# Hybrid layer: long convolutions, dilated attention, merge and gated feed-forward

A Trainium2 kernel in Tile, and a series of changes to it. Each change is traced through the code, then its result is given.

The kernel builds one layer over 2304 tokens in two requests, 256 and 2048 long. `mixers` traces input projections, filter generation, modulation vectors, Hyena convolutions and three dilations of attention; `weave` interleaves these Python generators by rate, and `output_ffn` then merges the branches and runs the feed-forward part. TensorE multiplies float32 data, much of it split into a rounded part and a remainder, ScalarE and VectorE evacuate PSUM and split, GpSimd works on SBUF operands, and DMA queues move tiles to and from DRAM. Pools are stacked from the left and right ends of on-chip memory, and Tile derives the semaphores and slot releases from the order in which the code accesses each tile. A read is ordered after a write only if the code has already issued that write.

## The inputs

The reference program's inputs, by name, type and shape:

~~~text
x_prompt: float32 [1, 256, 1024]
x_sample: float32 [1, 2048, 1024]
c_prompt: float32 [1, 1024]
c_sample: float32 [1, 1024]
ada_w: float32 [1, 1024, 6144]
ada_b: float32 [1, 6144]
norm1_g: float32 [1, 1024]
w_in: float32 [1, 1024, 3072]
hy_short_w: float32 [1, 3, 1536]
hy_short_b: float32 [1, 1536]
hy_pos_w1: float32 [1, 33, 64]
hy_pos_b1: float32 [1, 64]
hy_sin_freq: float32 [1, 2, 64]
hy_pos_w2: float32 [1, 64, 64]
hy_pos_b2: float32 [1, 64]
hy_pos_w3: float32 [1, 64, 2048]
hy_decay: float32 [1, 2, 2, 512]
hy_skip: float32 [1, 2, 512]
hy_out_g: float32 [1, 512]
attn_out_g: float32 [1, 512]
w_out: float32 [1, 1024, 1024]
norm2_g: float32 [1, 1024]
ffn_w_gate: float32 [1, 1024, 2816]
ffn_w_up: float32 [1, 1024, 2816]
ffn_conv_w: float32 [1, 3, 2816]
ffn_conv_b: float32 [1, 2816]
ffn_w_down: float32 [1, 2816, 1024]
final_g: float32 [1024]
~~~

## The kernel

This version passes the check below. Parts that the changes do not touch are left out, as marked.

~~~python
import math
from contextlib import ExitStack
import numpy as np
import concourse.bass as bass
import concourse.tile as tile
from concourse import mybir
from concourse.masks import make_identity
from concourse._compat import with_exitstack
F32 = mybir.dt.float32
F32R = mybir.dt.float32r
AF = mybir.ActivationFunctionType
ALU = mybir.AluOpType
AX = mybir.AxisListType
PSUM = bass.MemoryType.PSUM
DRAM = bass.MemoryType.DRAM
P = 128
D = 1024
NT = 2304
LP, LS = 256, 2048
C = 512
NF = 22
EPS = 1e-6
REQ = ((0, LP), (LP, LS))
DILS = (1, 4, 16)
def _round12(x):
    x = np.ascontiguousarray(x, dtype=np.float32)
    b = x.view(np.uint32).astype(np.uint64)
    b = (b + 0x7FF + ((b >> 12) & 1)) & 0xFFFFF000
    return b.astype(np.uint32).view(np.float32)
def _hilo(x):
    x = np.asarray(x, dtype=np.float32)
    hi = _round12(x)
    return np.stack([hi, _round12(x - hi)])
def _dft(L):
    N = 2 * L
# ... lines 36 to 90 left out
def _features():
    def order(L):
        nh = L // 128
        return _feat(L).reshape(64, 2, nh, 33).transpose(2, 1, 0, 3).reshape(L, 33)
    fp, fs = order(LP), order(LS)
    halves = [np.concatenate([fp[h * 128:(h + 1) * 128], fs[h * 1024:(h + 1) * 1024]]) for h in range(2)]
    return np.ascontiguousarray(np.transpose(np.stack(halves), (2, 0, 1)))
def _slopes():
    return np.array([2.0 ** (-(h + 1)) for h in range(8)], np.float32)
def _attn_bias():
    s = _slopes()[:, None, None]
    def mk(rel, ok, dil):
        b = s * (np.abs(rel) * dil).astype(np.float32)[None]
        return np.where(ok[None], b, np.float32(1e30)).astype(np.float32)
# ... lines 105 to 116 left out
    def cols(v):
        return np.ascontiguousarray(v.reshape(-1, P).T)
# ... lines 119 to 155 left out
class Hybrid:
    def __init__(self, tc, a, y):
        self.tc, self.nc, self.a, self.y = tc, tc.nc, a, y
    def pool(self, st, name, bufs=1, space=None, side=None):
        kw = {} if space is None else {"space": space}
        if space is not DRAM:
            kw["reuse_waits"] = "tile"
        if side is not None:
            kw["side"] = side
        return st.enter_context(self.tc.tile_pool(name=name, bufs=bufs, **kw))
    def sub(self, eng, lo, x, hi):
        eng.tensor_tensor(out=lo, in0=x, in1=hi.bitcast(F32), op=ALU.subtract)
    def mm3(self, out, wh, wl, xh, xl, first, last):
        mm = self.nc.tensor.matmul
        mm(out, wh, xh, start=first, stop=False)
        mm(out, wh, xl, start=False, stop=False)
        mm(out, wl, xh, start=False, stop=last)
    def setup(self, st):
# ... lines 174 to 176 left out
        self.ident = cp.tile([P, P], F32, name="ident")
        make_identity(nc, self.ident)
        self.ones = cp.tile([P, P], F32, name="ones")
        nc.vector.memset(self.ones, 1.0)
        self.eps = cp.tile([P, 1], F32, name="eps")
        nc.vector.memset(self.eps, EPS)
        def ld(name, shape):
            t = cp.tile(shape, F32, name="c_" + name)
            nc.sync.dma_start(out=t, in_=a[name])
            return t
# ... lines 187 to 192 left out
        self.mod = cp.tile([P, 6, 8, 2], F32, name="mod")
        self.ga = cp.tile([P, 2, 8, 2], F32, name="ga")
        d = self.dr
        self.tok = {k: d.tile([NT, C], F32, name="d_" + k) for k in ("hv", "x1", "x2", "av", "hy")}
        self.qT = d.tile([C, NT], F32, name="d_qT")
        self.kT = d.tile([C, NT], F32, name="d_kT")
        self.Od = [d.tile([NT, 4, 132], F32, name=f"d_O{b}") for b in range(3)]
        self.rnc = [[d.tile([1, C], F32, name=f"d_rnc{r}{o}") for o in range(2)] for r in range(2)]
        self.x1T = d.tile([P, 8, 2, NT // 2], F32, name="d_x1T")
        self.opT = d.tile([P, 7, 4, NT // 2], F32, name="d_opT")
    def weave(self, streams, until=None):
        live = [x for x in streams if x[0] is not None]
        while live:
            x = min(live, key=lambda y: (y[2] + 0.5) / y[1])
            x[2] += 1
            try:
                next(x[0])
            except StopIteration:
                g, x[0] = x[0], None
                live.remove(x)
                if until is not None and g is until:
                    return
# ... lines 215 to 223 left out
    def ada_tensor(self, pool, psp):
        nc = self.nc
        ps = [psp.tile([P, 512], F32, tag=t, name="adaps", bufs=2) for t in ("ps", "ps", "pf")]
        for j in range(8):
            raw = pool.tile([P, 1536], F32, tag="ada", name="ada", bufs=4)
# ... lines 229 to 232 left out
        row = pool.tile([2, 1536], F32, tag="adar", name="adar", bufs=1)
        for c in range(3):
            nc.scalar.copy(row[:, 512 * c:512 * c + 512], ps[c][0:2])
        pt = psp.tile([P, 512], F32, tag="pf", name="adat", bufs=2)
# ... lines 237 to 241 left out
    def ada_rows(self, pool):
        nc = self.nc
        t = pool.tile([P, 2, 1024], F32, name="crows")
        nc.scalar.dma_start(out=t, in_=self.a["c_rows"].rearrange("r n -> (r n)").partition_broadcast(P))
        nc.scalar.activation(t, t, AF.Silu)
        return t
    def ada_vector(self, s, pool, rows, bufs, ms=range(8)):
        nc = self.nc
        for m in ms:
            raw = pool.tile([P, 1024], F32, tag="adat", name="adat", bufs=bufs)
            nc.sync.dma_start(out=raw, in_=self.a["ada_t"][s, m])
            junk = pool.tile([P, 1024], F32, tag="adaj", name="adaj", bufs=1)
# ... lines 254 to 257 left out
    def sin_layer(self, wp, ps, n, b, sf, out, tagp):
        nc = self.nc
        v = nc.vector
        u = wp.tile([P, 384], F32, tag="su", name=tagp + "u", bufs=2)[:, :n]
        k = wp.tile([P, 384], F32, tag="sk", name=tagp + "k", bufs=2)[:, :n]
# ... lines 263 to 274 left out
    def filters(self, psp):
        nc, a = self.nc, self.a
        self.fA = [[self.dr.tile([P, L // 64, C], F32, name=f"d_fA{r}{o}") for o in range(2)]
                   for r, (_, L) in enumerate(REQ)]
        with ExitStack() as st:
            hp = self.pool(st, "f_h", side="left")
            Hh = hp.tile([P, NT], F32R, name="Hh")
            Hl = hp.tile([P, NT], F32R, name="Hl")
            with ExitStack() as s2:
                wp = self.pool(s2, "f_mlp", side="left")
                w1 = wp.tile([33, 64], F32, name="w1")
                w2 = wp.tile([P, 64], F32, name="w2")
                pb = wp.tile([P, 4], F32, name="pb")
                ft = wp.tile([33, 2, 1152], F32, name="ft")
# ... lines 289 to 292 left out
                for q in range(3):
                    cs = slice(384 * q, 384 * q + 384)
                    h1, h2 = (wp.tile([P, 384], F32, tag=t, name=t, bufs=2) for t in ("h1", "h2"))
                    hh, hl = (wp.tile([P, 384], F32R, tag=t, name=t, bufs=2) for t in ("hh", "hl"))
                    ps = psp.tile([P, 512], F32, tag="pf", name="mlp1", bufs=2)
# ... lines 298 to 300 left out
                    ps = psp.tile([P, 512], F32, tag="pf", name="mlp2", bufs=2)
# ... lines 302 to 324 left out
            for r in range(2):
                f1.append(cp.tile([P, 2, 2, P], F32R, name=f"fkt{r}"))
                nc.gpsimd.dma_start(out=f1[r], in_=a[f"f1_{r}"][:, 1:3])
                tn.append(cp.tile([P, REQ[r][1] // 128], F32, name=f"tn{r}"))
                nc.sync.dma_start(out=tn[r], in_=a[f"tn_{r}"])
            for o in range(2):
                ab = fp.tile([P, 1024], F32, tag="absd", name="absd")
                w3s = fp.tile([P, 1024], F32R, tag="W3s", name="W3s")
                oc = slice(1024 * o, 1024 * o + 1024)
                nc.sync.dma_start(out=ab, in_=a["decay"][oc].partition_broadcast(P))
                for d in range(2):
                    w3 = fp.tile([P, C], F32, tag="w3", name="w3")
# ... lines 337 to 347 left out
    def filter_unit(self, r, o, cp, wp, psp, hsl, w3s, ab, f1, tn):
# ... lines 349 to 352 left out
        A = self.fA[r][o]
        def step1(n2, F):
            hi = wp.tile([P, C], F32R, tag="fhi", name="fhi", bufs=3)
            lo = wp.tile([P, C], F32R, tag="flo", name="flo", bufs=3)
            nc.scalar.copy(hi, F)
            self.sub(nc.gpsimd, lo, F, hi)
            ps = psp.tile([P, 512], F32, tag="pf", name="fs1", bufs=2)
            w = f1[:, 1 if n2 == 0 else 0]
            self.mm3(ps, w[:, 0], w[:, 1], hi, lo, True, True)
            ae = wp.tile([P, C], F32, tag="fae", name="fae", bufs=3)
            nc.scalar.copy(ae, ps)
            nc.sync.dma_start(out=A[:, n2, :], in_=ae)
        acc = cp.tile([P, C], F32, tag="acc", name="acc", bufs=2)
        nc.gpsimd.memset(acc, 0.0)
        def halves(q, F):
            for d in range(2):
                E = wp.tile([P, C], F32, tag="fE", name="fE", bufs=2)
                cs = slice(d * C, (d + 1) * C)
                nc.scalar.activation(E, ab[:, cs], AF.Exp, scale=tn[:, q:q + 1])
                ps = psp.tile([P, 512], F32, tag="ps", name="fw3")
# ... lines 373 to 381 left out
        for grp in sched:
            F = {}
            for q in grp:
                for h in range(2):
                    n2 = q + h * nh
                    F[n2] = wp.tile([P, C], F32, tag="fF", name=f"F{n2}", bufs=6)
# ... lines 388 to 390 left out
            for n2, t in F.items():
                t2 = wp.tile([P, C], F32, tag="fabs", name="fabs", bufs=2)
                nc.scalar.activation(t2, t, AF.Abs)
                nc.gpsimd.tensor_tensor(out=acc, in0=acc, in1=t2, op=ALU.add)
            if grp == (0,):
                ps = psp.tile([P, 512], F32, tag="pf", name="fnr", bufs=2)
                nc.tensor.matmul(ps[0:1, :], self.ones[:, 0:1], acc, start=True, stop=True)
                nr = wp.tile([1, C], F32, tag="fnr", name="fnr", bufs=1)
# ... lines 399 to 401 left out
                rn = wp.tile([1, C], F32, tag="fnr", name="frn", bufs=1)
# ... lines 403 to 407 left out
    PASS = (
# ... lines 409 to 412 left out
    RW = 386
    OWN = ((0, 768), (768, 1536), (1536, 2304))
    def segs(self, c0, n):
        out = []
        for r, (off, L) in enumerate(REQ):
            s, e = max(c0, off), min(c0 + n, off + L)
            if s < e:
                out.append((r, s - c0, e - c0))
        return out
    def x_tile(self, wp, c0, n, j):
        x = wp.tile([P, 2, self.RW], F32, tag="x", name="x", bufs=self.XB)[:, :, :n]
        self.nc.sync.dma_start(out=x, in_=self.a["xT"][:, j:j + 2, c0:c0 + n])
        return x
    def x_rstd(self, psp, acc, c0, n):
        nc = self.nc
        rs = self.rs[:, c0:c0 + n]
        ps = psp.tile([P, 512], F32, tag="pt", name="rsps", bufs=2)[:, :n]
        for k in range(2):
            nc.tensor.matmul(ps, self.ones, acc[:, k], start=(k == 0), stop=(k == 1))
        nc.scalar.activation(rs, ps, AF.Sqrt, scale=1.0 / D, bias=self.eps)
        nc.vector.reciprocal(rs, rs)
    def input_rstd(self, wp, w2, psp, p):
        nc = self.nc
        c0, c1 = sum(self.PASS[p - 1][1]), sum(self.PASS[p][1])
        for s0, s1 in ((c0, (c0 + c1) // 2), ((c0 + c1) // 2, c1)):
            n = s1 - s0
            acc = w2.tile([P, 2, self.RW], F32, tag="rsacc", name="rsacc", bufs=1)[:, :, :n]
# ... lines 440 to 448 left out
    def normed(self, x, c0, n):
        self.nc.vector.tensor_tensor(out=x, in0=x, in1=self.rs[:, c0:c0 + n].unsqueeze(1).broadcast_to([P, 2, n]),
                                     op=ALU.mult)
    def first_input(self, wp, w2, psp):
        nc = self.nc
        X = []
        for i, (c0, n) in enumerate(self.PASS[0]):
            acc = w2.tile([P, 2, self.RW], F32, tag="rsacc", name="rsacc", bufs=1)[:, :, :n]
            for j in range(0, 8, 2):
# ... lines 458 to 461 left out
                else:
                    sq = wp.tile([P, 772], F32, tag="u", name="sq", bufs=2).rearrange("p (k n) -> p k n", k=2)[:, :, :n]
# ... lines 464 to 481 left out
    def modulated(self, wp, p):
        X = []
# ... lines 484 to 489 left out
    def split(self, hp, X, H):
        nc = self.nc
        for i, j, _, n, x in X:
            hi = hp.tile([P, 2, self.RW], F32R, tag=f"hh{i}{j}", name="hThi")[:, :, :n]
            lo = hp.tile([P, 2, self.RW], F32R, tag=f"hl{i}{j}", name="hTlo")[:, :, :n]
            nc.scalar.copy(hi, x)
            self.sub(nc.vector, lo, x, hi)
            H[i] += [(hi[:, k], lo[:, k]) for k in range(2)]
    XB = 8
    def load_w(self, wp, src, k, tag, n=8, raws=3, bufs=2):
        nc = self.nc
        raw = wp.tile([P, 8, P], F32, tag="wraw", name=tag + "raw", bufs=raws)[:, :n]
        nc.sync.dma_start(out=raw, in_=src)
        hi = wp.tile([P, 8, P], F32R, tag="whi", name=tag + "hi", bufs=bufs)[:, :n]
        lo = wp.tile([P, 8, P], F32R, tag="wlo", name=tag + "lo", bufs=bufs)[:, :n]
# ... lines 505 to 507 left out
    def project(self, hp, wp, w2, psp, ms, H=None):
        nc, a = self.nc, self.a
        pending = []
        def flush():
            while pending:
                pending.pop(0)()
        def to_tokens(src, dst, o0, o1, k):
            def go():
                for t0 in range(0, 6, 3):
                    ps = psp.tile([P, 512], F32, tag="pt", name="pjt", bufs=2)
# ... lines 518 to 520 left out
                    if t0 == 0:
                        tt = wp.tile([P, 6, P], F32, tag="tt", name="tt", bufs=2)
# ... lines 523 to 525 left out
        for p in range(3):
            if p == 0 and H is None:
                X = self.modulated(wp, 0)
            if p or H is None:
                H = [[], []]
# ... lines 531 to 534 left out
            for m in ms:
                wh, wl = self.load_w(wp, a["w_in"][m], m, "wi", raws=2)
                u = wp.tile([P, 772], F32, tag="u", name="u", bufs=2)
                for (c0, n), hs in zip(self.PASS[p], H):
                    ps = psp.tile([P, 512], F32, tag="ps", name="pj")
# ... lines 540 to 557 left out
                yield
                if p < 2 and m == ms[2] and w2 is not None:
                    yield from self.input_rstd(wp, w2, psp, p + 1)
                if p < 2 and m == ms[5]:
                    X = self.modulated(wp, p + 1)
        flush()
    def short_conv(self, wp, u, base, o0, o1, m):
        nc = self.nc
        c = wp.tile([P, 768], F32, tag="cv", name="cv", bufs=2)
        for r, (off, L) in enumerate(REQ):
# ... lines 568 to 570 left out
            w = self.short[:, m]
            nc.gpsimd.tensor_scalar(out=c[:, s - o0:e - o0], in0=u[:, s - base:e - base], scalar1=w[:, 1:2],
                                    scalar2=w[:, 3:4], op0=ALU.mult, op1=ALU.add)
            s2 = max(s, off + 1)
# ... lines 575 to 580 left out
    def time_major(self, t, r, q):
        off, L = REQ[r]
        nh = L // 128
        v = t[off:off + L].rearrange("(i h n) c -> h i n c", h=2, n=nh)
        return [v[h, :, q:q + 2] for h in range(2)]
    def ring(self, wp, name, dt=F32):
        return wp.tile([P, 2, C], dt, tag="hr", name=name, bufs=self.HR)
    HR = 4
    def hyena_first(self, wp, psp, r, An, n, z):
        nc = self.nc
        f1 = self.hc[r][0]
        for k in range(2):
            S = self.ring(wp, "hS", F32R)
            for h in range(2):
                own, oth = slice(64 * h, 64 * h + 64), slice(64 - 64 * h, 128 - 64 * h)
                nc.scalar.copy(S[own, h], z[own, k])
                self.sub(nc.vector, S[oth, h], z[own, k], S[own, h])
            ae = self.ring(wp, "hae")
            for h in range(2):
                ps = psp.tile([P, C], F32, tag="hpt", name="hs1", bufs=1)
# ... lines 601 to 605 left out
    def hyena_second(self, wp, psp, r, o, A, B):
        nc = self.nc
        n2c = REQ[r][1] // 64
        rnc = wp.tile([P, C], F32, tag="hrn", name="hrn", bufs=1)
# ... lines 610 to 616 left out
        for g in range(n2c + 1):
            cur = None
            if g < n2c:
                i = g % 2
                if i == 0:
                    gs = slice(g, g + 2)
                    tab = wp.tile([P, 2, 2, P], F32, tag="htab", name="htab", bufs=2)
# ... lines 624 to 626 left out
                    xk = wp.tile([P, 2, C], F32, tag="hk", name="hk", bufs=1)
                    nc.sync.dma_start(out=xk, in_=Kg[:, gs])
                ps = psp.tile([P, C], F32, tag="hps", name="hs2k")
                nc.tensor.matmul(ps, tab[:, i, 0], xk[:, i], start=True, stop=True)
                K = wp.tile([P, C], F32, tag="hK", name="hK", bufs=2)
                nc.vector.tensor_tensor(out=K, in0=ps, in1=rnc, op=ALU.mult)
                ps = psp.tile([P, C], F32, tag="hps", name="hs2z")
                nc.tensor.matmul(ps, tab[:, i, 0], xz[:, i], start=True, stop=True)
                t1 = wp.tile([P, C], F32, tag="ht1", name="ht1", bufs=3)
                t2 = wp.tile([P, C], F32, tag="ht2", name="ht2", bufs=1)
# ... lines 637 to 644 left out
            if prev is not None:
                g2, tb, pp = prev
                ps = psp.tile([P, C], F32, tag="hpt", name="hs3", bufs=1)
# ... lines 648 to 655 left out
    def hyena(self, wp, psp, r):
# ... lines 657 to 660 left out
        A = [self.dr.tile([P, n2c, C], F32, name=f"d_hA{r}{o}") for o in range(2)]
        B = [self.dr.tile([n2c * P, C], F32, name=f"d_hB{r}{o}") for o in range(2)]
        An = [x.rearrange("m (h n) c -> n m h c", h=2) for x in A]
        def rows_in(t, q0, name):
            z = wp.tile([P, 2, C], F32, tag="hz", name=name, bufs=2)
            for h, rows in enumerate(self.time_major(t, r, q0)):
                nc.sync.dma_start(out=z[64 * h:64 * h + 64], in_=rows)
            return z
        for q0 in range(0, nh, 2):
            yield from self.hyena_first(wp, psp, r, An[0], q0, rows_in(self.tok["hv"], q0, "hz"))
        for o in range(2):
            yield from self.hyena_second(wp, psp, r, o, A[o], B[o])
            Bm = B[o].rearrange("(m h n) c -> n m h c", h=2, n=nh)
            for q0 in range(0, nh, 2):
                x = rows_in(self.tok["x2" if o else "x1"], q0, "hg")
                for k in range(2):
                    D = self.ring(wp, "hD")
                    nc.sync.dma_start(out=D, in_=Bm[q0 + k])
                    ps = psp.tile([P, C], F32, tag="hpt", name="hs4", bufs=1)
# ... lines 680 to 688 left out
    def hyena_consts(self, cp):
        nc, a = self.nc, self.a
        self.hc = []
        for r in range(2):
            f1 = cp.tile([P, 2, P], F32R, name=f"hf1{r}")
            nc.gpsimd.dma_start(out=f1, in_=a[f"f1_{r}"][:, 0])
            gi = cp.tile([P, 64], F32, name=f"hgi{r}")
# ... lines 696 to 712 left out
    def attention_values(self, wp, b, cs):
        nc = self.nc
        dil = DILS[b]
        vt = wp.tile([P, 22, P], F32, tag="aV", name="aV", bufs=2)
# ... lines 717 to 745 left out
    def attention(self, wp, psS, psT, psO):
        nc, a = self.nc, self.a
        q1, q2 = [], []
        def scores(heads, g, i, blk, ot, bias, b):
            r, kind, _ = g
            res, j, nb = blk
            dil = DILS[b]
            off, L = REQ[r]
            ps = psS.tile([P, 2, 256], F32, tag="aS", name="aS")
            sb = wp.tile([P, 2, 256], F32, tag="aP", name="aP", bufs=2)
            for hh in range(2):
                Qh, Ql, Ks = heads[hh]
                t0 = off + res + dil * P * j
                qs = slice(t0, t0 + dil * (P - 1) + 1, dil)
                if kind == "win":
                    qa, qb = Qh[:, qs], Ql[:, qs]
                    k0 = max(0, P * j - 64)
                    n = min(nb * P, P * j + 192) - k0
                    v0, N = 0, n
                    b0 = k0 - (P * j - 64)
                    m0 = off + res + dil * k0
                    rhs = Ks[:, m0:m0 + dil * (n - 1) + 1:dil]
                elif kind == "res":
                    qa, qb = Qh[:, qs], Ql[:, qs]
                    e = res - res % 2
                    rhs = Ks[:, off:off + L].rearrange("p (j s) -> p s j", s=dil)[:, e:e + 2]
                    v0, n, N, b0 = P * (res % 2), P, 256, 0
                else:
                    qa, qb = Qh[:, off + j:off + L:2], Ql[:, off + j:off + L:2]
                    rhs = Ks[:, off:off + L].rearrange("p (j s) -> p s j", s=2)
                    v0, n, N, b0 = P * j, P, 256, 256 if b == 1 else 128
                nc.tensor.matmul(ps[:, hh, :N], qa, rhs, start=True, stop=False)
                nc.tensor.matmul(ps[:, hh, :N], qb, rhs, start=False, stop=True)
            for hh in range(2):
                mn, dn = ot[:, i, 128 + hh:129 + hh], ot[:, i, 130 + hh:131 + hh]
                nc.vector.tensor_tensor_reduce(out=sb[:, hh, :n], in0=ps[:, hh, v0:v0 + n],
                                               in1=bias[:, hh, b0:b0 + n], scale=1.0, scalar=3e38,
                                               op0=ALU.add, op1=ALU.min, accum_out=mn)
                nc.scalar.activation(sb[:, hh, :n], sb[:, hh, :n], AF.Exp, scale=-1.0, bias=mn, accum_out=dn)
            return sb, n
        def flip(x):
            sb, n, first = x["sb"], x["n"], x["first"]
            ch = [(0, 64), (64, 128)] if first else [(0, P)] + ([(P, n - P)] if n > P else [])
            pt = psT.tile([P, 2, 2, P], F32, tag="aT", name="aT")
            for hh in range(2):
                for c, (c0, cn) in enumerate(ch):
                    nc.tensor.transpose(pt[:cn, hh, c], sb[:, hh, c0:c0 + cn], self.ident)
            pe = wp.tile([P, 2, 2, P], F32, tag="aPT", name="aPT", bufs=3)
            eng = nc.vector.tensor_copy if x["k"] % 3 == 0 else nc.scalar.copy
# ... lines 795 to 800 left out
        def values(x):
            po, vt, i, pe, ch = x["po"], x["vt"], x["i"], x["pe"], x["ch"]
            for hh in range(2):
                hs = slice(64 * hh, 64 * hh + 64)
                for c, (c0, cn) in enumerate(ch):
                    nc.tensor.matmul(po[:, i, hs], pe[:cn, hh, c], vt[:cn, x["v"] + c * x["vs"], hs],
                                     start=(c == 0), stop=(c == len(ch) - 1))
            if x["last"]:
                ot, n = x["ot"], x["i"] + 1
                nc.vector.tensor_copy(ot[:, :n, 0:P], po[:, :n])
                x["store"]()
        def store(b, hp, g, ot):
            r, kind, blks = g
            dil = DILS[b]
            off, L = REQ[r]
            O = self.Od[b][off:off + L, hp]
            res, j, nb = blks[0]
            def go():
                if kind == "win":
                    rows = O.rearrange("(j p s) k -> s p j k", p=P, s=dil)[res]
                    nc.sync.dma_start(out=rows[:, j:j + len(blks)], in_=ot[:, :len(blks)])
                elif kind == "res":
                    rows = O.rearrange("(p s) k -> p s k", s=dil)
                    nc.sync.dma_start(out=rows[:, res:res + len(blks)], in_=ot[:, :len(blks)])
                else:
                    nc.sync.dma_start(out=O.rearrange("(p s) k -> p s k", s=2), in_=ot[:, :len(blks)])
            return go
        def prepare(hp, out):
            out += [[wp.tile([P, NT], F32R, tag=t, name=t, bufs=4) for t in ("Qh", "Ql", "Ks")] for _ in range(2)]
            up = slice(64, 128)
            for c0 in range(0, NT, 576):
                cc = slice(c0, c0 + 576)
                for hh, (Qh, Ql, Ks) in enumerate(out):
                    hr = slice(64 * (2 * hp + hh), 64 * (2 * hp + hh) + 64)
                    for t, src in ((Ql, self.qT), (Ks, self.kT)):
                        for d in range(2):
                            nc.sync.dma_start(out=t[64 * d:64 * d + 64, cc].bitcast(F32), in_=src[hr, cc])
                    nc.scalar.copy(Qh[:, cc], Ql[:, cc].bitcast(F32))
                    self.sub(nc.vector, Ql[:, cc], Ql[:, cc].bitcast(F32), Qh[:, cc])
                    kh = wp.tile([P, 576], F32R, tag="kh", name="kh", bufs=1)
                    nc.scalar.copy(kh[up], Ks[up, cc].bitcast(F32))
                    self.sub(nc.gpsimd, Ks[up, cc], Ks[up, cc].bitcast(F32), kh[up])
                    nc.vector.tensor_copy(Ks[0:64, cc], Ks[0:64, cc].bitcast(F32))
                    yield
        k = 0
        nxt = []
        for _ in prepare(0, nxt):
            pass
        for hp in range(4):
            cs = slice(hp * P, hp * P + P)
            heads, nxt = nxt, []
            ahead = prepare(hp + 1, nxt) if hp < 3 else iter(())
            yield
            for b in range(3):
# ... lines 855 to 857 left out
                bias = wp.tile([P, 2, 384], F32, tag="aB", name="aB", bufs=2)
                nc.sync.dma_start(out=bias[:, :, :w], in_=a["abias"][:, 2 * hp:2 * hp + 2, lo:lo + w])
                vt, vbase = self.attention_values(wp, b, cs)
                for g in self.attention_groups(b):
                    r, kind, blks = g
                    ot = wp.tile([P, 4, 132], F32, tag="aO", name="aO", bufs=3)
                    po = psO.tile([P, 4, P], F32, tag="aOp", name="aOp")
                    for i, blk in enumerate(blks):
                        res, j, nb = blk
                        sb, n = scores(heads, g, i, blk, ot, bias, b)
                        x = dict(sb=sb, n=n, first=(kind == "win" and j == 0), k=k, po=po, vt=vt, i=i, ot=ot,
                                 last=(i == len(blks) - 1), store=store(b, hp, g, ot))
                        if kind == "win":
                            x["v"], x["vs"] = vbase[r] + j * dil + res, dil
# ... lines 872 to 874 left out
                        if k % 6 == 0:
                            next(ahead, None)
                        yield
                        q1.append(x)
# ... lines 879 to 885 left out
            for _ in ahead:
                pass
        for y in q1:
            flip(y)
# ... lines 890 to 892 left out
    RATES = dict(p1=42, f=90, ad=36, h1=110, p2=39, h2=180, at=440)
    def mixers(self):
        R = self.RATES
        proj, first, atn, left, hy = (ExitStack() for _ in range(5))
        ps = self.pool(proj, "p_ps", bufs=2, space=PSUM, side="right")
        psF = self.pool(left, "f_ps", bufs=2, space=PSUM, side="left")
        hp = self.pool(proj, "p_h", side="right")
        wp = self.pool(proj, "p_w", side="right")
        w2 = self.pool(first, "p_w2", side="right")
        self.rs = hp.tile([P, NT], F32, name="rs")
        f = self.filters(psF)
        with ExitStack() as st:
            ap = self.pool(st, "ada1", side="right")
            rows = self.ada_rows(ap)
            X = self.first_input(wp, w2, ps)
            self.weave([[self.ada_tensor(ap, psF), 8, 0], [self.ada_vector(0, ap, rows, 3, range(4, 8)), 4, 0]])
            self.ada_finish(0)
        H = [[], []]
        for i in range(0, 8, 4):
            self.split(hp, self.modulate(X[i:i + 4], True), H)
        g = self.project(hp, wp, w2, ps, range(0, 12), H)
        for x in (g, f, f, f):
            next(x)
        self.weave([[f, R["f"], 0], [g, R["p1"], 0]])
        left.close()
        first.close()
        hb = self.pool(hy, "h_c", side="left")
        self.hyena_consts(hb)
        wh = self.pool(hy, "h_w", side="left")
        psH = self.pool(hy, "h_ps", bufs=2, space=PSUM, side="left")
        def units():
            for r in range(2):
                yield from self.hyena(wh, psH, r)
        h = [units(), R["h1"], 0]
        with ExitStack() as st:
            ap = self.pool(st, "ada2", side="left")
            def rest():
                rows = self.ada_rows(ap)
                for i in (2, 3, 4, 5):
                    yield from self.ada_vector(i, ap, rows, 1)
                    self.ada_finish(i)
            g = self.project(hp, wp, None, ps, range(12, 24))
            self.weave([h, [rest(), R["ad"], 0], [g, R["p2"], 0]], until=g)
        proj.close()
        psS = self.pool(atn, "m_psS", bufs=2, space=PSUM, side="right")
        psT = self.pool(atn, "m_psT", bufs=2, space=PSUM, side="right")
        psO = self.pool(atn, "m_psO", bufs=1, space=PSUM, side="right")
        h[1:] = [R["h2"], 0]
        self.weave([[self.attention(self.pool(atn, "m_a", side="right"), psS, psT, psO), R["at"], 0], h])
        atn.close()
        hy.close()
    def merged(self, wp, psp, mg, c0):
        nc = self.nc
        v = nc.vector
        mh = wp.tile([P, 8, 256], F32R, tag="omh", name="omh", bufs=2)
        ml = wp.tile([P, 8, 256], F32R, tag="oml", name="oml", bufs=2)
        ss = wp.tile([P, 4], F32, tag="oss", name="oss", bufs=2)
        tiles = []
        for i in range(2):
            rows = slice(c0 + i * P, c0 + (i + 1) * P)
            O = wp.tile([P, 3, 4, 132], F32, tag="oO", name="oO", bufs=2)
            for b in range(3):
                nc.sync.dma_start(out=O[:, b], in_=self.Od[b][rows])
            hy = wp.tile([P, C], F32, tag="ohy", name="ohy", bufs=2)
            nc.sync.dma_start(out=hy, in_=self.tok["hy"][rows])
            s = wp.tile([P, 3, 4, 2], F32, tag="os", name="os", bufs=2)
            g = wp.tile([P, 4, 2], F32, tag="og", name="og", bufs=2)
            mn, dn = O[:, :, :, 128:130], O[:, :, :, 130:132]
            v.tensor_tensor(out=g, in0=mn[:, 0], in1=mn[:, 1], op=ALU.min)
            v.tensor_tensor(out=g, in0=g, in1=mn[:, 2], op=ALU.min)
            for b in range(3):
                v.tensor_tensor(out=s[:, b], in0=g, in1=mn[:, b], op=ALU.subtract)
            nc.scalar.activation(s, s, AF.Exp)
            v.tensor_tensor(out=dn, in0=dn, in1=s, op=ALU.mult)
            v.tensor_tensor(out=g, in0=dn[:, 0], in1=dn[:, 1], op=ALU.add)
            v.tensor_tensor(out=g, in0=g, in1=dn[:, 2], op=ALU.add)
            v.reciprocal(g, g)
            at = wp.tile([P, C], F32, tag="oat", name="oat", bufs=2)
            av = at.rearrange("p (h k e) -> p h k e", h=4, k=2)
            for b in range(3):
                v.tensor_tensor(out=s[:, b], in0=s[:, b], in1=g, op=ALU.mult)
                ob = O[:, b, :, 0:128].rearrange("p h (k e) -> p h k e", k=2)
                wb = s[:, b].unsqueeze(3).broadcast_to([P, 4, 2, 64])
                v.tensor_tensor(out=av if b == 0 else ob, in0=ob, in1=wb, op=ALU.mult)
                if b:
                    nc.gpsimd.tensor_tensor(out=av, in0=av, in1=ob, op=ALU.add)
            junk = O[:, 0, :, 0:128]
            nc.scalar.activation(junk, hy.rearrange("p (h e) -> p h e", h=4), AF.Square, accum_out=ss[:, 2 * i:2 * i + 1])
            nc.scalar.activation(junk, at.rearrange("p (h e) -> p h e", h=4), AF.Square, accum_out=ss[:, 2 * i + 1:2 * i + 2])
            tiles.append((hy, at))
        rs = wp.tile([P, 4], F32, tag="ors", name="ors", bufs=2)
        nc.scalar.activation(rs, ss, AF.Sqrt, scale=1.0 / C, bias=self.eps)
        v.reciprocal(rs, rs)
        for i, pair in enumerate(tiles):
            for k, t in enumerate(pair):
                v.scalar_tensor_tensor(out=t, in0=t, scalar=rs[:, 2 * i + k:2 * i + k + 1],
                                       in1=mg[:, k * C:(k + 1) * C], op0=ALU.mult, op1=ALU.mult)
                ps = psp.tile([P, 512], F32, tag="pt", name="ot", bufs=2)
                pv = ps.rearrange("p (c t) -> p c t", c=4)
                for c in range(4):
                    nc.tensor.transpose(pv[:, c], t[:, c * P:(c + 1) * P], self.ident)
                dst = slice(4 * k, 4 * k + 4), slice(i * P, (i + 1) * P)
                nc.scalar.copy(mh[:, dst[0], dst[1]], pv)
                self.sub(v, ml[:, dst[0], dst[1]], pv, mh[:, dst[0], dst[1]])
        return mh, ml
    def output(self, psp, ap):
        nc, a = self.nc, self.a
        last = None
        with ExitStack() as st:
            cp = self.pool(st, "o_c", side="left")
            wp = self.pool(st, "o_w", side="left")
            mg = cp.tile([P, 1024], F32, name="mg")
            nc.sync.dma_start(out=mg, in_=a["mixg"].partition_broadcast(P))
            nxt = self.merged(wp, psp, mg, 0)
            W = []
            for m in range(8):
                raw = wp.tile([P, 8, 256], F32, tag="ox", name="oraw", bufs=2)[:, :, :P]
                nc.sync.dma_start(out=raw, in_=a["w_out"][m])
                hi = cp.tile([P, 8, P], F32R, name=f"owh{m}")
                lo = cp.tile([P, 8, P], F32R, name=f"owl{m}")
# ... lines 1013 to 1015 left out
            for c0 in range(0, NT, 256):
                r = 0 if c0 < LP else 1
                mh, ml = nxt
                xT = wp.tile([P, 8, 256], F32, tag="ox", name="ox", bufs=2)
# ... lines 1020 to 1023 left out
                for m in range(8):
                    ps = psp.tile([P, 512], F32, tag="ps", name="om")
# ... lines 1026 to 1029 left out
                    sq = (ap if m == 0 else wp).tile([P, 256], F32, tag="osq", name="osq", bufs=2)
# ... lines 1031 to 1035 left out
                    if m == 3 and last is not None:
                        px, pacc, pc, pr = last
                        rs = wp.tile([P, 256], F32, tag="ors2", name="ors2", bufs=1)
                        self.rstd(psp.tile([P, 512], F32, tag="pr", name="rstd", bufs=1), [pacc], rs)
# ... lines 1040 to 1044 left out
    def ffn_block(self, vp, xT, rs, c0, r, js):
# ... lines 1046 to 1049 left out
        V = vp.tile([P, 2, 2, n, P], F32, tag="fV", name="fV", bufs=1)
        T = vp.tile([P, 4, n, P], F32, tag="fT", name="fT", bufs=1)
# ... lines 1052 to 1064 left out
    def rstd(self, ps, parts, rs):
        nc = self.nc
        ps = ps[:, :rs.shape[1]]
        for i, x in enumerate(parts):
            nc.tensor.matmul(ps, self.ones, x, start=(i == 0), stop=(i == len(parts) - 1))
        nc.scalar.activation(rs, ps, AF.Sqrt, scale=1.0 / D, bias=self.eps)
        nc.vector.reciprocal(rs, rs)
    B11, T1, T2, T4, T3, B21, B22 = range(7)
    HB = 578
    FB = ((0, 0), (1152, 1148))
    CH = ((0, 290), (290, 578))
    def output_ffn(self):
        with ExitStack() as top, ExitStack() as s:
# ... lines 1078 to 1080 left out
            H = {}
# ... lines 1082 to 1095 left out
            self.Gd = self.dr.tile([P, NF // 2, 7, NT // 2], F32, name="d_G")
            self.Sd = {i: self.dr.tile([P, 4, NF // 2, P], F32, name=f"d_S{i}") for i in range(7)}
            for b in range(2):
                if b:
                    H = {}
# ... lines 1101 to 1105 left out
    def operand(self, x, i, j):
        return self.hpool[x, i].tile([P, self.HB], F32R, tag=f"h{x}{i}{j}", name=f"h{x}{i}")
# ... lines 1108 to 1118 left out
    def weights7(self, wp, src):
        nc = self.nc
        v = nc.vector
        raw = wp.tile([P, 2, 2, 4, P], F32, tag="wraw", name="wraw", bufs=2)
        nc.sync.dma_start(out=raw, in_=src)
        A11, A12, A21, A22 = raw[:, 0, 0], raw[:, 0, 1], raw[:, 1, 0], raw[:, 1, 1]
        def parts(x, eng):
            hi = wp.tile([P, 4, P], F32R, tag="whi", name="whi", bufs=3)
            lo = wp.tile([P, 4, P], F32R, tag="wlo", name="wlo", bufs=3)
            nc.scalar.copy(hi, x)
            self.sub(eng, lo, x, hi)
            return hi, lo
        def combine(x, y, op):
            s = wp.tile([P, 4, P], F32, tag="ws", name="ws", bufs=4)
            v.tensor_tensor(out=s, in0=x, in1=y, op=op)
            return s
# ... lines 1135 to 1145 left out
    def product(self, wp, psp, src, H, emit, ahead=None):
# ... lines 1147 to 1149 left out
        for i, (wh, wl) in enumerate(self.weights7(wp, src)):
            for c, (s, e) in enumerate(self.CH):
                n = e - s
                ps = psp.tile([P, 512], F32, tag="ps", name=f"w{i}")[:, :n]
                for j in range(4):
                    self.mm3(ps, wh[:, j], wl[:, j], H[i, j][0][:, s:e], H[i, j][1][:, s:e], j == 0, j == 3)
                k = wp.tile([P, 290], F32, tag=f"k{i}", name=f"k{i}", bufs=2)[:, :n] if i in (0, 1, 2, 4) else None
# ... lines 1157 to 1173 left out
    def gate_up(self, b, psp, gp, wp, H, ahead):
        nc, a = self.nc, self.a
        N = 2 * self.HB
        t0, c0 = self.FB[b]
        own = t0 - c0
        for q in range(NF // 2):
            gs = [gp.tile([P, N], F32, tag=f"gs{k}", name="gs", bufs=1) for k in range(2)]
            cv = [gp.tile([P, 1152], F32, tag=f"cv{k}", name="cv", bufs=1) for k in range(2)]
            def gate(eng, k, h, s, n, x, y):
                out = gs[k].rearrange("p (t e) -> p e t", e=2)[:, h, s:s + n]
                eng.tensor_tensor(out=out, in0=x, in1=y, op=ALU.add)
            def up(eng, k, h, s, n, x, y):
                u = wp.tile([P, 290], F32, tag="us", name="us", bufs=3)[:, :n]
                eng.tensor_tensor(out=u, in0=x, in1=y, op=ALU.add)
                o = own // 2
                s1, e1 = max(s, o), min(s + n, o + 576)
                nc.gpsimd.tensor_tensor(out=G[k][:, h, s1 - o:e1 - o], in0=u[:, s1 - s:e1 - s],
                                        in1=cv[k].rearrange("p (t e) -> p e t", e=2)[:, h, s1 - o:e1 - o], op=ALU.mult)
            self.product(wp, psp, a["w_gate"][q], H, gate)
            if b == 0 and q == 0:
                acc, c1, r1 = self.last
                rs = gp.tile([P, 256], F32, tag="fr", name="fr", bufs=1)
                self.rstd(psp.tile([P, 512], F32, tag="ps", name="rstd"), [acc], rs)
                for j in range(4):
                    xT = gp.tile([P, 2, 1, 256], F32, tag="fx", name="fx", bufs=1)
# ... lines 1199 to 1215 left out
            G = [x[:, :1152].rearrange("p (e t) -> p e t", e=2) for x in gs]
            self.product(wp, psp, a["w_up"][q], H, up, ahead if q == NF // 2 - 1 else None)
            T = [x.rearrange("p (e t) -> p e t", e=2) for x in cv]
# ... lines 1219 to 1231 left out
    def down_sums(self, wp, n):
# ... lines 1233 to 1235 left out
        raw = wp.tile([P, 2, 2, 4, P], F32, tag="wraw", name="sraw", bufs=2)[:, :, :, :q1 - q0]
# ... lines 1237 to 1239 left out
        S = {}
        for i, x in ((self.B11, A11), (self.B21, A12), (self.T4, A22)):
            nc.sync.dma_start(out=self.Sd[i][:, mp, q0:q1], in_=x)
        for i, x, y, op in ((1, A21, A22, ALU.add), (2, 1, A11, ALU.subtract), (6, A12, 2, ALU.subtract),
                            (4, A11, A21, ALU.subtract)):
            S[i] = wp.tile([P, 4, P], F32, tag="ws", name="sw", bufs=4)[:, :q1 - q0]
# ... lines 1246 to 1256 left out
    def down_first(self, wp, T, W):
        nc = self.nc
        self.ring_at = 0
        NQ = NF // 2
# ... lines 1261 to 1266 left out
        raw = wp.tile([P, 2, 2, 4, P], F32, tag="wraw", name="draw", bufs=2).rearrange("p r k q m -> p (r k q) m")[:, :NQ]
# ... lines 1268 to 1270 left out
        for q0 in range(0, NQ, 4):
            k = min(4, NQ - q0)
            hi, lo = (wp.tile([P, 4, P], F32R, tag="w" + x, name="dw" + x, bufs=3)[:, :k] for x in ("hi", "lo"))
# ... lines 1274 to 1276 left out
    def down(self, psp, T0, W0, close):
# ... lines 1278 to 1280 left out
        def matmuls(T, W, cs):
            pss = [(c, psp.tile([P, 512], F32, tag="ps", name="fd")[:, :hn]) for c in cs]
            for c, ps in pss:
                cc = slice(hn * c, hn * c + hn)
                for q, (xh, xl) in enumerate(T):
                    self.mm3(ps, *W[q], xh[:, cc], xl[:, cc], q == 0, q == NQ - 1)
            return pss
        pss = matmuls(T0, W0, (0, 1))
        close()
        with ExitStack() as st:
            dp = self.pool(st, "d_w", side="left")
            def weights(i, mp):
                lo = dp.tile([P, NQ, P], F32R, tag="dwl", name="dwl", bufs=3)
# ... lines 1294 to 1296 left out
                hi = dp.tile([P, NQ, P], F32R, tag="dwh", name="dwh", bufs=3)
# ... lines 1298 to 1304 left out
            def out(q, mp):
                return dp.tile([P, n], F32, tag=f"o{q}{mp}", name="o" + q, bufs=1)
            def add(o, pss, x):
                for c, ps in pss:
                    cc = slice(hn * c, hn * c + hn)
                    v.tensor_tensor(out=o[:, cc], in0=ps, in1=x[:, cc], op=ALU.add)
            def residual(b, m, e, x, cs, new):
                c0, c1 = hn * cs[0], hn * cs[-1] + hn
                x1 = dp.tile([P, n], F32, tag="x1", name="x1", bufs=2)
# ... lines 1314 to 1322 left out
                else:
# ... lines 1324 to 1327 left out
                    else:
                        o = acc[e][0][:, c0:c1]
                        nc.gpsimd.tensor_tensor(out=o, in0=o, in1=sq[:, c0:c1], op=ALU.add)
                kept[m, e] = x
            def finish(b, e, c, acc, kept):
                cc = slice(hn * c, hn * c + hn)
                rs = dp.tile([P, hn], F32, tag="rs", name="rs3", bufs=1)
                self.rstd(psp.tile([P, 512], F32, tag="ps", name="rstd"), [x[:, cc] for x in acc], rs)
                for m in range(8):
                    x = kept[m, e][:, cc]
                    gain = self.gains[:, 2, m:m + 1]
                    if m % 3 == 1:
                        nc.scalar.mul(x, x, gain)
                        nc.gpsimd.tensor_tensor(out=x, in0=x, in1=rs, op=ALU.mult)
                    else:
                        v.scalar_tensor_tensor(out=x, in0=x, scalar=gain, in1=rs, op0=ALU.mult, op1=ALU.mult)
                    nc.sync.dma_start(out=self.y[:, m, e, b * n + hn * c:b * n + hn * c + hn], in_=x)
            def result(b, i, mp, pss):
                cs = [c for c, _ in pss]
                if i == self.B11:
                    if b:
                        K[mp] = out("K", mp)
                    for c, ps in pss:
                        nc.scalar.copy(K[mp][:, hn * c:hn * c + hn], ps)
                elif i == self.T2:
                    if b:
                        U[mp] = out("U", mp)
                    add(U[mp], pss, K[mp])
                elif i == self.B21:
                    add(K[mp], pss, K[mp])
                    residual(b, 2 * mp, 0, K[mp], cs, mp == 0)
                elif i == self.T3:
                    V[mp] = out("V", mp)
                    add(V[mp], pss, U[mp])
                elif i == self.T4:
                    X = out("X", mp)
                    add(X, pss, V[mp])
                    residual(b, 2 * mp + 1, 0, X, cs, False)
                elif i == self.T1:
                    add(U[mp], pss, U[mp])
                    add(V[mp], pss, V[mp])
                    residual(b, 2 * mp + 1, 1, V[mp], cs, mp == 0)
                else:
                    add(U[mp], pss, U[mp])
                    residual(b, 2 * mp, 1, U[mp], cs, False)
            order = (self.B11, self.T2, self.B21, self.T3, self.T4, self.T1, self.B22)
            prods = [(b, i) for b in range(2) for i in order]
            steps = []
            for p, (b, i) in enumerate(prods):
                both = p + 1 < len(prods)
                steps += [(p, mp, cs) for cs in (((0, 1),) if both else ((0,), (1,))) for mp in range(4)]
            K, U, V, kept, acc, later = {}, {}, {}, {}, {}, []
            W = {1: weights(self.B11, 1)}
            T = {0: T0}
            for s, (p, mp, cs) in enumerate(steps):
                b, i = prods[p]
                if s + 2 < len(steps):
                    W[s + 2] = weights(prods[steps[s + 2][0]][1], steps[s + 2][1])
                if p + 1 < len(prods):
                    T.setdefault(p + 1, []).extend(self.down_chunk(*prods[p + 1], q) for q in range(3 * mp, min(NQ, 3 * mp + 3)))
                if s:
                    pss = matmuls(T[p], W.pop(s), cs)
                if later:
                    finish(*later.pop(0))
                result(b, i, mp, pss)
                if mp == 3 and i in (self.T4, self.B22):
                    e = int(i == self.B22)
# ... lines 1395 to 1398 left out
def hybrid_layer_kernel(ctx: ExitStack, tc: tile.TileContext, a, y):
    k = Hybrid(tc, a, y)
    k.setup(ctx)
    k.mixers()
    k.output_ffn()
def kernel(**inputs):
# ... lines 1405 to 1409 left out
    for name, v in lay.items():
        arrays[f"in_{name}"] = v
        a[name] = nc.dram_tensor(f"in_{name}", v.shape, mybir.dt.from_np(v.dtype), kind="ExternalInput").ap()
    y = nc.dram_tensor("out_y", (P, 8, 2, NT // 2), F32, kind="ExternalOutput").ap()
# ... lines 1414 to 1419 left out
~~~

## The check

Each version is built for the chip and then run in the instruction-level simulator with its race detector on. The run must end, and the outputs must be finite and agree with the reference within bounds. A version can fail by a data race (a PSUM bank conflict among them), a semaphore race, a deadlock, NaN or inf, wrong values, a read of memory that it has not written, or a refusal by the build. The simulator fills memory that was never written with NaN and refuses most reads of bytes that still belong to an earlier tile. Tile gives a tile its slot at its first write; tiles of one tag take their slots in the order in which the code first writes them, while other ready work may be reordered; a deadlock over slots is found when the kernel is built.

## Change 1, to the kernel above

~~~diff
--- before.py
+++ after.py
@@ -754,7 +754,7 @@
             ps = psS.tile([P, 2, 256], F32, tag="aS", name="aS")
             sb = wp.tile([P, 2, 256], F32, tag="aP", name="aP", bufs=2)
             for hh in range(2):
-                Qh, Ql, Ks = heads[hh]
+                Ql, Ks, Qh = heads[hh]
                 t0 = off + res + dil * P * j
                 qs = slice(t0, t0 + dil * (P - 1) + 1, dil)
                 if kind == "win":
~~~

In `scores`, the list taken from `heads[hh]` is unpacked as `Ql, Ks, Qh` instead of `Qh, Ql, Ks`. Two things are to be checked: whether each name in `scores` is bound to the tile that `prepare` filled for that role, and whether the two matmuls into `ps[:, hh, :N]` together give the full query-key scores.

`prepare` builds each entry of `out` with `for t in ("Qh", "Ql", "Ks")`, so `heads[hh]` is a list in that order. It fills the first tile with the rounded query and the second with the remainder from `self.sub`, each repeated on both 64-partition halves. The third holds the rounded key on partitions 0-63 and the key remainder on 64-127. Unpacked as `Ql, Ks, Qh`, the name `Ql` is the rounded query, `Ks` is the query remainder and `Qh` is the key. None of the three names has its own tile.

The two matmuls contract 128 partitions, and their sum should be (rounded query + query remainder) times (rounded key + key remainder). Now `rhs` is cut from the query remainder. `qa` adds key times query remainder, and `qb` adds twice the rounded query times query remainder. No product of the rounded query with the key is formed.

All three tiles are `[P, NT]` in `F32R` and `prepare` writes every column, so the build and the reads go through. The exponentials are finite but weigh the values wrongly in both requests.

Verdict: it gives wrong values.

Result: the version gave wrong values.

~~~text
output 0 (1, 256, 1024): relative error 4.424e-01 (under 2e-2 is asked for); farthest at (0, 134, 477): 0.6017777919769287 for -4.906371116638184
output 1 (1, 2048, 1024): relative error 4.086e-01 (under 2e-2 is asked for); farthest at (0, 260, 153): -1.9660078287124634 for -7.147141456604004
~~~

## Change 2, to the kernel above

This one passes the check and is taken as given; a later change starts from it.

~~~diff
--- before.py
+++ after.py
@@ -594,7 +594,7 @@
             for h in range(2):
                 own, oth = slice(64 * h, 64 * h + 64), slice(64 - 64 * h, 128 - 64 * h)
                 nc.scalar.copy(S[own, h], z[own, k])
-                self.sub(nc.vector, S[oth, h], z[own, k], S[own, h])
+                self.sub(nc.gpsimd, S[oth, h], z[own, k], S[own, h])
             ae = self.ring(wp, "hae")
             for h in range(2):
                 ps = psp.tile([P, C], F32, tag="hpt", name="hs1", bufs=1)
@@ -844,8 +844,9 @@
                     yield
         k = 0
         nxt = []
-        for _ in prepare(0, nxt):
-            pass
+        own = prepare(0, nxt)
+        next(own)
+        next(own)
         for hp in range(4):
             cs = slice(hp * P, hp * P + P)
             heads, nxt = nxt, []
@@ -864,6 +865,8 @@
                     po = psO.tile([P, 4, P], F32, tag="aOp", name="aOp")
                     for i, blk in enumerate(blks):
                         res, j, nb = blk
+                        if hp == 0:
+                            next(own, None)
                         sb, n = scores(heads, g, i, blk, ot, bias, b)
                         x = dict(sb=sb, n=n, first=(kind == "win" and j == 0), k=k, po=po, vt=vt, i=i, ot=ot,
                                  last=(i == len(blks) - 1), store=store(b, hp, g, ot))
~~~

## Change 3, to the kernel above

~~~diff
--- before.py
+++ after.py
@@ -938,7 +938,7 @@
         psT = self.pool(atn, "m_psT", bufs=2, space=PSUM, side="right")
         psO = self.pool(atn, "m_psO", bufs=1, space=PSUM, side="right")
         h[1:] = [R["h2"], 0]
-        self.weave([[self.attention(self.pool(atn, "m_a", side="right"), psS, psT, psO), R["at"], 0], h])
+        self.weave([[self.attention(self.pool(atn, "m_a", side="left"), psS, psT, psO), R["at"], 0], h])
         atn.close()
         hy.close()
     def merged(self, wp, psp, mg, c0):
~~~

The pool `m_a`, which holds the attention tiles, is opened with `side="left"` instead of `side="right"`. Two things are to be checked: whether `m_a` fits above `h_c` and `h_w` on the left within the SBUF bytes free there, and whether pools on that side close in stack order, with earlier tiles in those bytes released before `m_a` tiles are written.

When `m_a` opens, `proj.close()` has closed `p_h` and `p_w`, `first.close()` has closed `p_w2`, and the `with` block has closed `ada2`. `h_c` and `h_w` remain on the left, and `mixers` has no SBUF pool open on the right. The free bytes are one gap beyond `h_w`. The printed `m_a` tiles need 110592 bytes per partition for the twelve `Qh`, `Ql` and `Ks` slots plus 47552 for the rest, whichever end they are counted from. The same gap holds the pool at its right end in the kernel above, so it also holds it at the left end.

`m_a` is entered on `atn` after `h_c` and `h_w` were entered on `hy`. `atn.close()` stands before `hy.close()`, so the last pool on the left closes first, and no pool opens on that side during the weave. Inside `atn` the PSUM pools stay on the right.

The bytes above `h_w` last held tiles such as those of `ada2`. `rest()` is in no later weave, so no later instruction touches them. Tile makes a reuse wait for all accessors of the old tile, and `prepare(0, nxt)` still writes all four chunks before any `scores` call.

Verdict: it passes the check.

Result: the version passed the check.

## Change 4, to the kernel above

~~~diff
--- before.py
+++ after.py
@@ -890,7 +890,7 @@
             q2.append(y)
         for y in q2:
             values(y)
-    RATES = dict(p1=42, f=90, ad=36, h1=110, p2=39, h2=180, at=440)
+    RATES = dict(p1=42, f=90, ad=24, h1=110, p2=39, h2=180, at=440)
     def mixers(self):
         R = self.RATES
         proj, first, atn, left, hy = (ExitStack() for _ in range(5))
~~~

The rate `ad` in `RATES`, which paces `rest()` in the third `weave` of `mixers`, goes from 36 to 24. Two things are to be checked: whether `rest()` runs through `ada_finish(5)` before `g` ends and `until=g` returns, and whether every part of `self.mod` and `self.ga` that later stages read has been written.

`weave` advances the stream with the smallest `(y[2] + 0.5) / y[1]`, so step n of a stream comes at (n - 0.5) / rate. `rest()` runs `ada_vector` for `i` of 2, 3, 4 and 5 over eight `m` each; the first weave rates this generator at 4 for `range(4, 8)`, one step per `m`. That is 32 steps, and `ada_finish(5)` comes in the 33rd. `g` has 36 steps from its printed `yield` (three passes, twelve `m`) and 39 by its rate `p2`. It therefore ends at 36.5/39 = 0.936 to 39.5/39 = 1.013. At rate 24, `rest()` has had 22 to 24 steps by then, and `until=g` returns.

Steps 1 to 8 serve `i = 2`, 9 to 16 serve 3, and 17 to 24 serve 4; `ada_finish(4)` would open step 25. So `ada_finish(4)`, `ada_vector(5, ...)` and `ada_finish(5)` are never traced. The last weave holds only attention and `h`, so nothing resumes `rest()`.

The lines that fill and read `self.mod` and `self.ga` are left out, but the part of `self.ga` that depends on those calls receives no write before a stage after `mixers` reads it. The read finds uninitialized memory, and on a chip it would take whatever lies there.

Verdict: it reads memory that it has not written, or goes out of bounds.

Result: the version read memory that it had not written, or went out of bounds.

~~~text
RuntimeError: Attempt to read data for sbuf tensor ga_81 (id: 15) accessed memory that's uninitialized
~~~

## Change 5, on top of change 2

~~~diff
--- before.py
+++ after.py
@@ -865,8 +865,6 @@
                     po = psO.tile([P, 4, P], F32, tag="aOp", name="aOp")
                     for i, blk in enumerate(blks):
                         res, j, nb = blk
-                        if hp == 0:
-                            next(own, None)
                         sb, n = scores(heads, g, i, blk, ot, bias, b)
                         x = dict(sb=sb, n=n, first=(kind == "win" and j == 0), k=k, po=po, vt=vt, i=i, ot=ot,
                                  last=(i == len(blks) - 1), store=store(b, hp, g, ot))
~~~

The `next(own, None)` before `scores` at `hp == 0` is removed, leaving the two `next(own)` calls ahead of the loop. Two things are to be checked: whether those two steps write every column of `Qh`, `Ql` and `Ks` that `scores` reads at `hp == 0`, and whether the tiles of `prepare(hp + 1, nxt)` get slots under `bufs=4` while `own` stays suspended.

`prepare` walks `range(0, NT, 576)`, four chunks of 576 columns, and yields after each head of each chunk. The two `next(own)` calls write columns 0 to 575 of `Qh`, `Ql` and `Ks` for both heads, and no printed line now resumes `own`. Request 1 has `off = 256` and `L = 2048`, so its queries occupy columns 256 to 2303. `merged` reads every row of `self.Od[b]`, so every one of those queries must pass through `qa` at `hp == 0`. In the `res` arm with `dil = 16` and `res = 0`, `Qh[:, qs]` takes columns 256 to 2288 in steps of 16, and 108 of its 128 columns lie at 576 or beyond. Nothing has written them.

The slots are not at fault. `own` holds two tiles per tag and `prepare(1, nxt)` takes two more, four of `bufs=4`; a suspended generator issues nothing, and the accesses at `hp == 0` are all traced before the tiles for `hp = 2` are made.

The break is the matmul's read of `Qh`. `m_a` opened over bytes of pools already closed, so the unwritten columns still belong to earlier tiles and the read is refused. A chip would multiply stale data. `Ql` and `Ks` lack the same columns.

Verdict: it reads memory that it has not written, or goes out of bounds.

Result: the version read memory that it had not written, or went out of bounds.

~~~text
RuntimeError: Attempt to read data for sbuf tensor Qh_9078 (id: 1404) accessed memory that's potentially conflicting with
  - crows_5247 (line 244, id: 870)
~~~
